# A change to a kernel

A Trainium2 kernel in raw Bass. Each change is traced through the code before it is run; then its result is given, and at the end why.

## The inputs

From the reference program:

~~~python
D_MODEL = 1024
BATCH = 1
SEQ = 512
DEPTH = 2
HEAD_DIM = 64
ROPE_DIMS = HEAD_DIM // 4
ROPE_THETA = 500000.0
Q_BLOCK = 128
CONV_W = 3
CONV_WIDTH = 512
DIFF_HEADS = 4
DIFF_V_DIM = 2 * HEAD_DIM
NSA_HEADS = 8
NSA_GROUPS = 2
NSA_HPG = NSA_HEADS // NSA_GROUPS
CMP_BLOCK = 32
CMP_STRIDE = 16
SEL_BLOCK = 64
SEL_TOPK = 16
N_LOCAL_SEL = 2
WINDOW = 512
PHI_HIDDEN = 128
BRANCH_WIDTH = 512
N_BRANCHES = 3
D_FF = 2816
ALPHA = (2 * DEPTH) ** 0.25
BETA = (8 * DEPTH) ** -0.25
LN_EPS = 1e-5
NEG = -1e30
BIG = 1e30
COL_SIZES = (CONV_WIDTH, CONV_WIDTH, CONV_WIDTH,
             DIFF_HEADS * 2 * HEAD_DIM, DIFF_HEADS * 2 * HEAD_DIM, DIFF_HEADS * DIFF_V_DIM,
             NSA_HEADS * HEAD_DIM, 6 * NSA_GROUPS * HEAD_DIM, N_BRANCHES * NSA_HEADS,
             N_BRANCHES * D_MODEL)
D_IN = sum(COL_SIZES)
SPLIT_POINTS = tuple(int(c) for c in np.cumsum(COL_SIZES)[:-1])
N_MIXERS = 2
N_A_LAYERS = (DEPTH + 1) // 2
N_B_LAYERS = DEPTH // 2
RMS_EPS = 1e-6
def setup_inputs(seed=0):
    out = dict(first_inputs(seed))
    for name, value in second_inputs(seed + 1).items():
        if name != "x":
            out[name + "_2"] = value
    return out
def setup_inputs(seed=0):
    import zlib
    import numpy as np
    out = dict(_drawn_inputs(seed))
    spreads = {}
    factors = {'diff_lambda': 2.957,
     'diff_subln': 6.569,
     'ffn_conv_b': 3.234,
     'a_gate_b_2': 8.0,
     'b_w1_2': 8.0,
     'b_w2_2': 8.0,
     'b_a0_2': 3.055,
     'b_a1_2': 3.023,
     'b_a2_2': 3.154,
     'b_gn_b_2': 8.0,
     'nsa_cmp_pos': 4.416,
     'a_conv_b_2': 3.256,
     'a_b_out_2': 3.48}
    for name, (base, spread) in spreads.items():
        noise = np.random.default_rng([zlib.crc32(name.encode()), seed]).standard_normal(out[name].shape)
        drawn = base * np.exp(spread * noise) if base else spread * noise
        out[name] = __import__('jax').numpy.asarray(drawn.astype(out[name].dtype))
    for name, factor in factors.items():
        out[name] = (out[name] * factor).astype(out[name].dtype)
    return out
~~~

## The kernel

This version passes the check below. Parts that the changes do not touch are left out, as marked.

~~~python
import concourse.bass as bass
from concourse import mybir
from concourse.alu_op_type import AluOpType as ALU
from contextlib import ExitStack
import math
import numpy as np
F32 = mybir.dt.float32
F32R = mybir.dt.float32r
ACT = mybir.ActivationFunctionType
AXX = mybir.AxisListType.X
P = 128
S = 512
D = 1024
KT = D // P
ST = S // P
DEPTH = 2
HD = 64
DH = 4
NH = 8
NG = 2
HPG = NH // NG
CMP_BLOCK, CMP_STRIDE = 32, 16
NCMP = (S - CMP_BLOCK) // CMP_STRIDE + 1
DFF = 2816
FT = DFF // P
# ... lines 26 to 28 left out
SCALE = HD ** -0.5
RING = 4
CHUNK = 8 * P
C_Z, C_DV, C_VSG, C_PHI, C_MERGE, C_WO, C_UP, C_DOWN = 28, 4, 4, 4, 36, 8, 2 * FT, 24
# ... lines 33 to 41 left out
Z_AB, Z_AC, Z_AV, Z_DQ, Z_DK, Z_NQ, Z_KC, Z_VC, Z_KS, Z_KW = 0, 4, 8, 12, 16, 20, 24, 25, 26, 27
CS_STEPS = 5
ROPE_TILES = list(range(Z_DQ, Z_NQ)) + [Z_KC, Z_KS, Z_KW] + list(range(Z_NQ, Z_KC))
NR = len(ROPE_TILES)
R_KC, R_NQ = ROPE_TILES.index(Z_KC), ROPE_TILES.index(Z_NQ)
# ... lines 47 to 49 left out
PCOL = {}
# ... lines 51 to 59 left out
for _name, _n in (("ident", P), ("rot", P), ("maskneg", P), ("mean", P), ("cmask", ST * NCMP),
                  ("cvalid", ST * NCMP), ("cos", S), ("sin", S), ("eps", 1)):
# ... lines 62 to 120 left out
UNITS = [("diff", qi, hp) for qi in range(ST) for hp in range(DH // 2)] + \
# ... lines 122 to 126 left out
U_SEL = DH // 2 * ST
U_CS = U_SEL - ST
NGATE = 3 * KT
Y_N = 12 + KT
assert NU == NGATE
B_BR = B_MERGE + NGATE
def build(nc, a, out, stop=None):
    ctx = ExitStack()
    with ctx:
        def sb(name, shape, dt=F32):
            return ctx.enter_context(nc.sbuf_tensor(name, shape, dt))
        def sem(name):
            return ctx.enter_context(nc.semaphore(name))
        ps = ctx.enter_context(nc.psum_tensor("ps", [P, 8, 512], F32))
        def both(name, shape):
            base = -(-nc.sbuf_base // 32) * 32
            whole = sb(name, shape)
# ... lines 144 to 146 left out
        sb("arena", [P, ARENA, S])
# ... lines 148 to 151 left out
        X, XL = over("X", 0, KT), over("X_lo", 0, KT, F32R)
# ... lines 153 to 156 left out
        Y, YL = over("Y", 44, 12), over("Y_lo", 44, 12, F32R)
        SCR = Y[:, 4:12, :]
        YB = over("YB", 56, ST).rearrange("p t (h d) -> p t h d", h=DH)
        YC = over("YC", 60, ST).rearrange("p t (h d) -> p t h d", h=NH)
# ... lines 161 to 164 left out
        NB = NG * NCMP
        BLK = SCR[:, 0:4, :].rearrange("p t s -> p (t s)")[:, 0:2 * 2 * 8 * NB].rearrange("p (a h e b) -> p a h e b", a=2, h=2, e=8)
        HB = SCR[0:NB, 6, 0:2 * P].rearrange("p (a h) -> p a h", a=2)
        YH = tiles(over("Y_hi_a", 28, 4, F32R), over("Y_hi", 16, 8, F32R))
        YLs = tiles(over("Y_lo_a", 44, 4, F32R), over("Y_lo_b", 24, 4, F32R), over("Y_lo_c", 36, 4, F32R))
        RS = sb("RS", [P, S])
# ... lines 171 to 179 left out
        ZL2 = over("Z_lo", 16, 28, F32R)
        HW, HL = over("H", 16, HALF), over("H_lo", 16, HALF, F32R)
        HR = over("H_hi", 16 + HALF, HALF, F32R)
        HRF = HR.bitcast(F32)
        PART = over("PART", 48, KT)
        MEMT, CST2T, RELU = over("MEM", 64, 4), over("CST2", 68, 4), over("RELU", 68, 4)
# ... lines 186 to 192 stand in the diff
        PAR = sb("PAR", [P, NPAR])
        H = sb("PHI", [P, 2, NG, NCMP])
        KCC = sb("KCC", [P, 32])
        VCC = sb("VCC", [32, NG, HD])
        CS = sb("CS", [P, ST, NH, NCMP])
        CM = sb("CM", [P, 4, ST * NH])
        AM = sb("AM", [P, 2, 4, 4])
        LAM = sb("LAM", [P, 2 * HD + 8])
        MS = sb("MS", [P, 2, ST * DH])
        LE = sb("LE", [P, 2, 2, 2, P + 2])
        def cst(name):
            c, n = CCOL[name]
            return CST[:, c:c + n]
# ... lines 206 to 215 left out
        zc = sem("zc")
        tokc = sem("tokc")
        gsig = sem("gsig")
        rot = sem("rot")
        rope = sem("rope")
        cmpin = sem("cmpin")
        cmp_step = sem("cmp_step")
        cs_step = sem("cs_step")
# ... lines 224 to 238 left out
        y_hi, y_lo = sem("y_hi"), sem("y_lo")
        const_r = sem("const_r")
# ... lines 241 to 257 left out
        JUNK = sb("JUNK", [P, 1])
        PAR2 = sb("PAR2", [P, NPAR2])
        LRU = sb("LRU", [P, 4, KT])
        MID = sb("MID", [P, 3, KT, RC])
# ... lines 262 to 271 left out
        CSF = CS[:].rearrange("p t h n -> p (t h n)")
        cos0 = CCOL["cos"][0]
        MIX = [[T[:, n, :] for n in range(KT)], [SPARE[:, n, :] for n in range(KT)]]
        TW, TA_, TG = Y[0:HD, 8, :], Y[HD:P, 8, :], Y[:, 10, :]
        AR = over("AR", 8, 2 * KT).rearrange("p (a n) s -> p a n s", a=2)
        BH, KH, VH = Y[:, 0:KT, :], Z[:, 8:16, :], Z[:, 16:24, :]
        G2W = CST[:, cos0:cos0 + D]
        LEF = LE[:].rearrange("p a b c t -> p (a b c t)")
        STAGE = Y[:, 11, :].rearrange("p (i c h t) -> p i c h t", i=2, c=RC, h=2)
        SOLVE = Z[:, 24:28, :].rearrange("p k s -> p (k s)").rearrange("p (i s t) -> p i s t", i=2, s=SUB)
        DIAG = [t.rearrange("p (h t) -> p h t", h=NHR) for t in (VSGF[:, 0:S], VSGF[:, S:2 * S], LEF[:, 0:S], LEF[:, S:2 * S])]
        X0 = Y[:, 8, :].rearrange("p (q t) -> p q t", q=QU)
        ZI = Y[:, 9, :].rearrange("p (q t) -> p q t", q=QU)
# ... lines 285 to 289 left out
        for L in range(2):
            g1 = SPARE[:, 0:2, :] if L == 0 else Z[:, 24:26, :]
            g2 = SPARE[:, 2:4, :] if L == 0 else Z[:, 26:28, :]
            xt, bktok = (SPARE[:, 4, :], SPARE[:, 5, :]) if L == 0 else (Y[:, 11, :], over("BKTOK", 72, 1)[:, 0, :])
# ... lines 294 to 325 left out
        MEM_FACTOR, MEM_FACTOR_T = SOLVE_TMP[:, 0:S2], MS[:, 0, 0:2]
# ... lines 327 to 350 left out
        rw = {k: sem(f"rw_{k}") for k in (
            "lora_a", "g2", "exp", "hat", "gram", "ext", "cut", "out0", "out1", "in", "solved", "back", "diag", "r", "prod", "bonus", "bv", "bias",
            "tr", "tok", "g1", "g1m", "x0", "g2g", "g2m", "xt0", "xt0c", "z", "zc", "xt1", "xt1c", "sh", "p", "pt", "ut", "utc", "pb",
# ... lines 354 to 359 left out
        def _(sp):
# ... lines 361 to 365 left out
            sp.dma_start(CST[:], a["cst"]).then_inc(cst_in, 16)
# ... lines 367 to 377 left out
        def _(pe):
# ... lines 379 to 435 left out
            def shift(l, i):
                pe.wait_ge(ln["dve"], (l * 2 + i) * 3 + LN_FIRST)
                mm(ps[:, 4, :], cst("mean"), X[:, 0, :], start=True, stop=True).then_inc(ln["sums"], 1)
            def sums(l, i):
                at = l * 2 + i
                pe.wait_ge(ln["dve"], at * LN_DVE + LN_SUM)
                mm(ps[:, 4, :], cst("mean"), RS[:], start=True, stop=False)
                pe.wait_ge(ln["qadd"], at * (KT - 3) + KT - 3)
                mm(ps[:, 5, :], cst("mean"), QSUM, start=True, stop=False)
            def sums_of(l, i, n):
                at, last = l * 2 + i, n == KT - 1
                pe.wait_ge(ln["xc"], at * KT + n + 1)
                ins = mm(ps[:, 4, :], cst("mean"), X[:, n, :], start=False, stop=last)
# ... lines 449 to 451 left out
                ins = mm(ps[:, 5, :], cst("mean"), SQ[n % 2], start=False, stop=last)
                if last:
                    ins.then_inc(ln["sums"], 1)
            def scores(l, u):
                kind, qi, which = UNITS[u]
                W = (qi + 1) * P
                if u > 0:
                    pe.wait_ge(at_exp, l * NU + u)
                for m in ((0, 1, 2, 3) if kind == "diff" else (0, 2, 1, 3)):
                    if kind == "diff":
                        h, o = 2 * which + m // 2, (m % 2) * HD
                        q, k = Z[o:o + HD, Z_DQ + h, qi * P:W], Z[o:o + HD, Z_DK + h, 0:W]
                    else:
                        o, r = (m // 2) * HD, 2 * which + m % 2
# ... lines 466 to 472 stand in the diff
                t = HEADS_BEFORE[u] + i
                if i == 0:
                    if kind == "diff":
                        pe.wait_ge(at_comb, l * (NU // 3) + u + 1)
                    else:
                        pe.wait_ge(at_exp, l * NU + u + 1)
                if i >= 2:
                    pe.wait_ge(at_pta, l * 2 * NU + 2 * u + i - 1)
                elif U_CS <= u < U_SEL:
                    pe.wait_ge(cs_pt, l * ST + u - U_CS + 1)
                elif u > U_SEL:
                    pe.wait_ge(at_ptd, l * 2 * (NU - U_SEL) + 2 * (u - 1 - U_SEL) + i + 1)
# ... lines 485 to 487 left out
                for kb in range(qi + 1):
                    ins = nc.tensor.transpose(ps[:, 4 + t % 2, kb * P:kb * P + P],
                                              PROB[:, (u % 2) * 4 + m, kb * P:kb * P + P], cst("ident"))
                ins.then_inc(at_tr, 1)
            def values(l, u, i):
                kind, qi, which = UNITS[u]
                t = HEADS_BEFORE[u] + i
                if i == 0:
                    if u == 0:
                        pe.wait_ge(cs_step, l * CS_STEPS + 2)
                    elif U_CS <= u < U_SEL:
# ... lines 499 to 503 left out
                else:
                    pe.wait_ge(at_ptd, l * 2 * (NU - U_SEL) + 2 * (u - U_SEL) + i - 1)
# ... lines 506 to 514 left out
            for l in range(DEPTH):
                Q = l * (CPL // RING)
                W0 = l * SPL
                first_quad(W0, 0, XH, XL, x_ready, l * 16, 2, (zc, l * C_Z), 2 if l == 0 else RING - 1)
                with pe.Fori(1, Z_DQ // RING) as i:
                    for j in range(RING):
                        pe.wait_ge(zc, l * C_Z + i * RING + (j + 1))
                        product(W0 + i * RING + j, j, j, XH, XL)
                def rotate(r0, r1):
                    for r in range(r0, r1):
                        if r > R_NQ:
                            pe.wait_ge(rope, l * NR + r - 1)
                        elif r >= 4:
                            pe.wait_ge(rope, l * NR + r - 3)
                        mm(ps[:, rot_bank(r), :], cst("rot"), Z[:, ROPE_TILES[r], :], start=True, stop=True).then_inc(rot, 1)
                pe.wait_ge(cst_in, 16)
                pe.wait_ge(const_r, 1)
                for q in range(Z_DQ // RING, C_Z // RING):
# ... lines 533 to 541 stand in the diff
                rotate(R_NQ, R_NQ + 2)
                pe.wait_ge(rope, l * NR + R_NQ)
                pe.wait_ge(cmpin, l + 1)
                for c in range(C_PHI):
                    kv, j = c // 2, (B_PHI + c) % RING
                    arrived(Q + (B_PHI + c) // RING, j)
                    for e in range(8):
# ... lines 549 to 551 left out
                rotate(R_NQ + 2, NR)
# ... lines 553 to 557 left out
                for kv in range(2):
                    ins = nc.tensor.transpose(ps[:, 6, kv * NB:kv * NB + NB], HB[:, kv, :], cst("ident")[0:NB, 0:NB])
# ... lines 560 to 562 left out
                for g in range(NG):
                    mm(ps[:, 4, g * 32:g * 32 + NCMP], par("phi_w2k"), H[:, 0, g, :], start=True, stop=True)
                    ins = mm(ps[0:NCMP, 5, g * HD:g * HD + HD], H[:, 1, g, :], par("phi_w2v"), start=True, stop=True)
# ... lines 566 to 568 left out
                for qi in range(ST):
                    for g in range(NG):
                        for r in range(HPG):
                            c = qi * P + r * 32
                            ins = mm(ps[:, 6 + g, c:c + NCMP], Z[g * HD:g * HD + HD, Z_NQ + r, qi * P:qi * P + P],
                                     KCC[g * HD:g * HD + HD, 0:NCMP], start=True, stop=True)
# ... lines 575 to 577 left out
                ins.then_inc(cs_step, 1)
                def turn_cs(u, qi):
                    pe.wait_ge(cs_step, l * CS_STEPS + 5)
                    pe.wait_ge(at_pta, l * 2 * NU + 2 * u)
                    for h in range(NH):
                        ins = nc.tensor.transpose(ps[0:NCMP, 4 + h // 4, (h % 4) * P:(h % 4) * P + P], CS[:, qi, h, :], cst("ident"))
                    ins.then_inc(cs_tr, 1)
                def values_cs(u, qi):
                    pe.wait_ge(cs_pt, l * ST + qi + 1)
                    pe.wait_ge(at_out, l * NU + u)
                    for h in range(NH):
                        e = SCR[0:NCMP, qi % 2 * 2 + h // 4, (h % 4) * P:(h % 4) * P + P]
                        ins = mm(ps[:, 6, h * HD:h * HD + HD], e, VCC[0:NCMP, h // HPG, :], start=True, stop=True)
                    ins.then_inc(cs_av, 1)
                for u in range(NU):
                    if u + 1 < NU:
                        scores(l, u + 1)
                    if U_CS <= u < U_SEL:
                        turn_cs(u, u - U_CS)
                    if u == 0:
                        pe.wait_ge(cs_step, l * CS_STEPS + 2)
# ... lines 599 to 601 left out
                    if U_CS <= u < U_SEL:
# ... lines 603 to 610 left out
                for c in range(4):
                    for t in range(ST):
                        ins = nc.tensor.transpose(ps[:, c, t * P:t * P + P], YB[:, t, c, :], cst("ident"))
# ... lines 614 to 616 left out
                for c in range(4):
                    for t in range(ST):
                        ins = nc.tensor.transpose(ps[:, 4 + c, t * P:t * P + P],
                                                  YC[:, t, 2 * c:2 * c + 2, :].rearrange("p h d -> p (h d)"), cst("ident"))
                    ins.then_inc(ytr, 1)
                def branch(b, p, c):
                    pe.wait_ge(w_lo, W0 + (n_split(B_BR) + c + 1))
                    for e in range(2):
                        n = 2 * p + e
                        pe.wait_ge(mg, l * 24 + b * 8 + n + 1)
                        for k in range(4):
                            ins = three(ps[:, n % 4, :], wh(c % RING, e * 4 + k), wl(c % RING, e * 4 + k),
                                        YH[b * 4 + k], YLs[b * 4 + k], k == 0, k == 3)
                    ins.then_inc(used, 1)
                pe.wait_ge(y_lo, l * Y_N + 8)
                for b in range(3):
                    if b == 2:
                        pe.wait_ge(y_lo, l * Y_N + 12)
                    for p in range(4):
                        branch(b, p, 4 * b + p)
                first_quad(W0 + n_split(B_WO), 0, MR, ML, y_lo, l * Y_N + 12, 1, (mg, l * 24 + 24), skewed=True)
# ... lines 638 to 669 left out
            def rms_out(i):
# ... lines 671 to 673 left out
                mm(ps[:, 5, :], cst("mean"), SQ2[(KT - 1) % 2], start=False, stop=True).then_inc(rms_var, 1)
# ... lines 675 to 686 left out
            def gemm(first, tiles, hi, lo, free, base, src, bank=0, event=None, before=None, skewed=False, second=None, third=None):
# ... lines 688 to 693 left out
                if event is not None:
                    other = (bank + RING) % 8
                    for j in range(RING):
                        if j == 1:
                            pe.wait_ge(in_add, IN_AT[event] + 1)
                            mm(ps[:, other + 3, :], cst("mean"), SQX[:, 0, :], start=True, stop=True).then_inc(rms_var, 1)
# ... lines 700 to 939 left out
                        ins = nc.tensor.transpose(ps[:, o, (2 * e + n) * P:(2 * e + n) * P + P], src[:, n0 + n, t], cst("ident"))
                ins.then_inc(rw["tr"], 1)
                for n in range(2):
                    ins = nc.tensor.transpose(ps[:, o + 1, n * P:n * P + P], VH[:, n0 + n, t], cst("ident"))
# ... lines 944 to 962 left out
                    ins = nc.tensor.transpose(ps[:, o + 2, q * P:q * P + P], X0[:, q, :], cst("ident"))
# ... lines 964 to 970 left out
            def inverse(u):
                B, o, n0, t, c = unit(u)
                pe.wait_ge(rw["xt0c"], u + 1)
                pe.wait_ge(rw["zc"], u + 1)
# ... lines 975 to 1020 left out
                    nc.tensor.transpose(ps[:, bank, n * P:n * P + P], YTOK[:, 2 * n:2 * n + 2, :].rearrange("p q i -> p (q i)"), cst("ident"))
# ... lines 1022 to 1065 left out
        def _(act):
# ... lines 1067 to 1079 left out
            def squared(l, i, n):
                at = l * 2 + i
                if n == KT - 1:
                    av(JUNK[:], cst("eps"), ACT.Sqrt)
# ... lines 1084 to 1087 left out
            def layer_norm(l, i, bias, following):
# ... lines 1089 to 1093 left out
                av(RS[:], QSUM, ACT.Sqrt, bias=cst("eps")).then_inc(s["act"], 1)
                if at == 2 * DEPTH - 1:
                    act.wait_ge(par2_in, 16)
                    for n in range(KT):
# ... lines 1098 to 1102 left out
                        av(AH[:, n, :], X[:, n, :], ACT.Copy, scale=par2("ln", n, 1)).then_inc(src_hi, 1)
# ... lines 1104 to 1109 left out
            act.sem_inc(zc, 4)
# ... lines 1111 to 1125 left out
            for l in range(DEPTH):
# ... lines 1127 to 1129 left out
                for j in range(RING):
# ... lines 1131 to 1133 left out
                    av(Z[:, j, :], ps[:, j, :], ACT.Copy).then_inc(zc, 1)
                with act.Fori(1, Z_NQ // RING) as i:
                    for j in range(RING):
                        act.wait_ge(used, C + i * RING + (j + 1))
                        ahead(Q + i, j)
                        av(Z[:, bass.ds(i * RING + j, 1), :], ps[:, j:j + 1, :], ACT.Copy).then_inc(zc, 1)
                for q, first in ((Z_NQ // RING, Z_KC), (Z_NQ // RING + 1, Z_NQ)):
                    for j in range(RING):
                        act.wait_ge(used, C + q * RING + (j + 1))
                        ahead(Q + q, j)
                        av(Z[:, first + j, :], ps[:, j, :], ACT.Copy).then_inc(zc, 1)
# ... lines 1145 to 1148 left out
                act.wait_ge(rope, l * NR + R_KC + 1)
# ... lines 1150 to 1166 left out
                av(LAM[:, 2 * HD + 2:2 * HD + 4], LAM[:, 2 * HD:2 * HD + 2], ACT.Exp).then_inc(lam_step, 1)
                def turned(u):
                    W = (UNITS[u][1] + 1) * P
                    for i in range(2):
# ... lines 1171 to 1174 left out
                        av(PT[:, t % 4, 0:W], ps[:, 4 + t % 2, 0:W], ACT.Copy).then_inc(at_pta, 1)
                def exps(u):
                    W = (UNITS[u][1] + 1) * P
# ... lines 1178 to 1180 left out
                    for m in range(4):
                        ins = av(PROB[:, (u % 2) * 4 + m, 0:W], ps[:, m, 0:W], ACT.Exp, bias=AM[:, u % 2, 1, m:m + 1],
                                 scale=SCALE, accum_out=AM[:, u % 2, 2, m:m + 1])
                    ins.then_inc(at_exp, 1)
                def gate(g):
                    act.wait_ge(used, C + B_MERGE + g + 1)
# ... lines 1187 to 1194 stand in the diff
                        act.wait_ge(cs_tr, l * ST + qi + 1)
                        if qi >= 2:
                            act.wait_ge(cs_av, l * ST + qi - 1)
# ... lines 1198 to 1211 stand in the diff
                    act.wait_ge(ytr, l * 8 + c + 1)
                    kw = {"scale": LAM[:, 2 * HD + 6:2 * HD + 7]} if c < 4 else {}
                    av(YH[4 + c], ps[:, c, :], ACT.Copy, **kw).then_inc(y_hi, 1)
                def merged_high(*tiles):
                    for n in tiles:
                        act.wait_ge(mg, l * 24 + 4 + 16 + n + 1)
                        av(MR[n], M[n], ACT.Copy).then_inc(y_hi, 1)
# ... lines 1219 to 1235 left out
                def up(i, first):
                    for e in range(2):
                        act.wait_ge(up_h, l * FT + i * 2 + (e + 1))
                        for v in range(2):
# ... lines 1240 to 1244 left out
                            av(T1[:, j, :], ps[:, j, :], ACT.Identity, bias=PAR[:, bass.ds(f + PCOL["up_b"][0], 1)],
                               scale=PAR[:, bass.ds(f + (PCOL["up_w"][0] + 2 * 2 * FT), 1)]).then_inc(up_a, 1)
# ... lines 1247 to 1267 left out
            def split_in(residual, gain, first=0, end=KT + 1):
                for n in range(first, end):
                    if n < KT:
                        act.wait_ge(xr2, residual * KT + n + 1)
                        av(AH[:, n, :], X[:, n, :], ACT.Copy, scale=gain[:, n:n + 1]).then_inc(src_hi, 1)
# ... lines 1273 to 1280 left out
            def out_tiles(first, i, gain, bank=0, bias=None):
                for n in range(KT):
# ... lines 1283 to 1286 left out
                    if bias is None:
                        squared(i, n, o)
                        av(N[:, n, :], o, ACT.Copy, scale=gain[:, n:n + 1]).then_inc(t_ready, 1)
                    else:
                        squared(i, n, o, bias=par2(bias, n, 1))
                        av(N[:, n, :], o, ACT.Identity, scale=gain[:, n:n + 1], bias=GB[:, n:n + 1]).then_inc(t_ready, 1)
# ... lines 1293 to 1310 left out
            def tail(l):
# ... lines 1312 to 1315 left out
                def values_copied(half):
                    for t in range(2):
                        av(MV[:, t, half * 512:half * 512 + 512], ps[:, 6 - 2 * half + t, :], ACT.Copy,
                           scale=MEM_FACTOR_T[:, t:t + 1]).then_inc(mv, 1)
# ... lines 1320 to 1412 left out
            for c in range(C_LRU_IN):
# ... lines 1414 to 1422 left out
                if c == 2:
                    act.wait_ge(rms_sq, 2 * KT)
                    for n in range(KT):
                        av(MN[:, n, :], MN[:, n, :], ACT.Copy, scale=par2("mem_norm", n, 1)).then_inc(mem_hi, 1)
# ... lines 1427 to 1429 left out
                if c == 10:
                    act.wait_ge(lru_rate, 1)
                    av(LRU[:, 1, :], LRU[:, 0, :], ACT.Exp, scale=-1.0).then_inc(lru_rate, 1)
# ... lines 1433 to 1451 left out
            for half in range(2):
# ... lines 1453 to 1456 left out
                for n in tiles:
                    av(Z[:, 8 + n, :], Y[:, n, :], ACT.Tanh, scale=LRU[:, 2, n:n + 1]).then_inc(lru_ea, 1)
# ... lines 1459 to 1461 left out
                for n in tiles:
                    av(N[:, n, :], Y[:, n, :], ACT.Exp, scale=LRU[:, 1, n:n + 1]).then_inc(lru_ea, 1)
                    av(Y[:, n, :], Y[:, n, :], ACT.Exp, scale=LRU[:, 3, n:n + 1]).then_inc(lru_ea, 1)
# ... lines 1465 to 1485 left out
            for n in range(KT):
# ... lines 1487 to 1490 left out
                av(VH[:, n, :], o, ACT.Square, scale=par2("k_k", n, 1)).then_inc(rkv, 1)
# ... lines 1492 to 1503 left out
            for n in range(KT):
# ... lines 1505 to 1510 left out
                av(Y[:, n, :], ps[:, 4 + n % 4, :], ACT.Sigmoid, bias=par2("a0", n, 1)).then_inc(la, 1)
            def exps(n):
# ... lines 1513 to 1517 left out
                av(Z[:, 24 + n % 4, :], N[:, n, :], ACT.Exp, scale=K0)
                av(N[:, n, :], N[:, n, :], ACT.Exp, scale=-K0)
                if n >= 2:
                    act.wait_ge(rw["hat"], n - 1)
                av(Y[:, 8 + n % 2, :], Y[:, n, :], ACT.Identity, scale=par2("k_a", n, 1), bias=GB[:, n:n + 1]).then_inc(rw["exp"], 1)
# ... lines 1523 to 1589 left out
            def below_copied(u):
# ... lines 1591 to 1596 left out
                ins.then_inc(rw["zc"], 1)
# ... lines 1598 to 1616 left out
            def output_root(u):
                act.wait_ge(rw["var"], u + 1)
                av(GN3, GN2, ACT.Sqrt, bias=par2("gn_eps"), scale=1.0 / HD).then_inc(rw["root"], 1)
# ... lines 1620 to 1632 left out
            for u in range(RU):
# ... lines 1634 to 1637 left out
                else:
                    round_chunk(B_RWO // RING, 0)
                if u >= 1:
                    output_squared(u - 1)
                solution_copied(u, upper, "ut", "utc")
                if after:
# ... lines 1644 to 1654 stand in the diff
                else:
                    round_chunk(B_RWO // RING, 2)
                if u in (1, 2):
                    bias(2 * u + 2)
                    bias(2 * u + 3)
                if u >= 1:
# ... lines 1661 to 1663 left out
            output_root(RU - 1)
# ... lines 1665 to 1672 left out
        def _(dve):
            v = nc.vector
            tt, ts, stt = v.tensor_tensor, v.tensor_scalar, v.scalar_tensor_tensor
            def remainder(lo, whole, hi, done, each=1):
                tt(lo, whole, hi, ALU.subtract).then_inc(done, each)
            def layer_norm(l, i, gain, bias, done, each):
                s, at = ln, l * 2 + i
                def less(*tiles):
                    for n in tiles:
                        tt(X[:, n, :], X[:, n, :], MEAN, ALU.subtract)
# ... lines 1683 to 1686 left out
                tt(QSUM, ps[:, 5, :], SQ[KT % 2], ALU.subtract).then_inc(s["dve"], 1)
# ... lines 1688 to 1692 left out
                for t in range(KT + 1):
# ... lines 1694 to 1698 left out
                    if t >= 1 and at == 2 * DEPTH - 1:
                        n = t - 1
                        dve.wait_ge(src_hi, HI0 + SRC["lru_in"] + n + 1)
                        stt(NL[:, n, :], X[:, n, :], par2("ln", n, 1), XHF[:, n, :], ALU.mult, ALU.subtract).then_inc(src_lo, 1)
                    elif t >= 1:
                        n = t - 1
                        dve.wait_ge(s["hi"], at * KT + n + 1)
                        stt(XL[:, n, :], X[:, n, :], par(bias, n, 1), XHF[:, n, :], ALU.add, ALU.subtract).then_inc(done, each)
            def whole_residual(l, i, ready, each, done):
# ... lines 1708 to 1719 left out
                for n in range(RING):
                    tt(X[:, n, :], X[:, n, :], SHIFT, ALU.subtract).then_inc(s["xc"], 1)
# ... lines 1722 to 1724 left out
                def ahead_of(n):
                    stt(X[:, n, :], xl[:, n, :], ALPHA, SHIFT, ALU.mult, ALU.subtract)
# ... lines 1727 to 1748 left out
            def maxima(l, u):
                W = (UNITS[u][1] + 1) * P
                dve.wait_ge(at_sc, l * NU + u + 1)
                v.tensor_reduce(AM[:, u % 2, 0, :], ps[:, 0:4, 0:W], AXX, ALU.max)
                dve.drain()
                ts(AM[:, u % 2, 1, :], AM[:, u % 2, 0, :], -SCALE, None, ALU.mult).then_inc(at_max, 1)
            def factors(l, u):
                kind, qi, which = UNITS[u]
                W = (qi + 1) * P
# ... lines 1758 to 1760 left out
                if kind == "diff":
                    ts(AM[:, u % 2, 3, 1:4:2], AM[:, u % 2, 3, 1:4:2], LAM[:, 2 * HD + 5:2 * HD + 6], None, ALU.mult)
                    dve.drain()
                    for i in range(2):
                        b = (u % 2) * 4 + 2 * i
                        ts(PROB[:, b + 1, 0:W], PROB[:, b + 1, 0:W], AM[:, u % 2, 3, 2 * i + 1:2 * i + 2], None, ALU.mult)
                    dve.drain()
                    for i in range(2):
                        b = (u % 2) * 4 + 2 * i
                        ins = stt(PROB[:, b, 0:W], PROB[:, b, 0:W], AM[:, u % 2, 3, 2 * i:2 * i + 1], PROB[:, b + 1, 0:W], ALU.mult, ALU.add)
# ... lines 1771 to 1776 left out
            def turned(l, u):
                W = (UNITS[u][1] + 1) * P
                for i in range(2, HEADS_OF[u]):
# ... lines 1780 to 1783 left out
                    v.tensor_copy(PT[:, t % 4, 0:W], ps[:, 4 + t % 2, 0:W]).then_inc(at_ptd, 1)
            def outputs(l, u):
# ... lines 1786 to 1790 left out
                else:
                    o = YC_ADD.rearrange("p (h d) -> p h d", h=HPG)
                    tt(o, ps[:, 6, 0:HPG * HD].rearrange("p (h d) -> p h d", h=HPG),
                       AM[:, u % 2, 3, :].unsqueeze(2).to_broadcast([P, HPG, HD]), ALU.mult)
                    dve.drain()
                    y = YC[:, qi].rearrange("p (g w r) d -> p w g (r d)", g=NG, w=HPG // 2)[:, which]
                    tt(y, y, YC_ADD.rearrange("p (g e) -> p g e", g=NG), ALU.add).then_inc(at_out, 1)
            for n in range(KT):
# ... lines 1799 to 1806 stand in the diff
                lam4 = par("lam").rearrange("p (a b d) -> p a b d", a=2, b=2)
                tt(LAM[:, 0:2 * HD].rearrange("p (a d) -> p a d", a=2), lam4[:, :, 0, :], lam4[:, :, 1, :], ALU.mult)
                dve.drain()
                v.tensor_reduce(LAM[:, 2 * HD:2 * HD + 2], LAM[:, 0:2 * HD].rearrange("p (a d) -> p a d", a=2), AXX, ALU.add).then_inc(lam_step, 1)
                ts(LAM[:, 2 * HD + 6:2 * HD + 7], par("subln"), par("lam_keep"), None, ALU.mult)
                dve.wait_ge(zc, l * C_Z + 4 + Z_DQ)
                for c in range(4):
                    tt(SCR[:, 4 + c, :], Z[:, Z_AC + c, :], Z[:, Z_AV + c, :], ALU.mult)
                dve.drain()
                for c in range(4):
                    ts(Y[:, c, :], SCR[:, 4 + c, :], par("conv_a", 8 + c, 1), None, ALU.mult)
                for k in (1, 0):
                    dve.drain()
                    for c in range(4):
                        y = Y[:, c, 2 - k:S]
                        stt(y, SCR[:, 4 + c, 0:S - 2 + k], par("conv_a", 4 * k + c, 1), y, ALU.mult, ALU.add)
                dve.drain()
                for c in range(4):
                    tt(Y[:, c, :], Y[:, c, :], Z[:, Z_AB + c, :], ALU.mult)
                dve.drain()
                def turn(first, end):
                    for r in range(first, end):
                        t = ROPE_TILES[r]
                        dve.wait_ge(rot, l * NR + r + 1)
                        tt(SCR[:, 4 + r % 2, :], ps[:, rot_bank(r), :], cst("sin"), ALU.mult)
                        tt(Z[:, t, :], Z[:, t, :], cst("cos"), ALU.mult)
                        dve.drain()
                        tt(Z[:, t, :], Z[:, t, :], SCR[:, 4 + r % 2, :], ALU.add).then_inc(rope, 1)
                turn(0, R_NQ)
                dve.wait_ge(kv_swap, l * 32 + 32)
                for kv in range(2):
                    for half in range(2):
                        p0 = PCOL["pos"][0] + kv * CMP_BLOCK + half * CMP_STRIDE
                        for g in range(NG):
                            for odd in range(2):
                                r = slice(odd * HD, odd * HD + HD)
                                src = Z[r, Z_KC + kv, :] if g == odd else SWAP[r, kv, :]
                                src = src.rearrange("p (n e two) -> p n e two", e=8, two=2)[:, half:half + NCMP, :, odd]
                                pos = PAR[r, p0 + odd:p0 + CMP_STRIDE:2].unsqueeze(1).to_broadcast([HD, NCMP, 8])
                                ins = tt(BLK[r, kv, half, :, g * NCMP:g * NCMP + NCMP].rearrange("p e n -> p n e"), src, pos, ALU.add)
                ins.then_inc(cmpin, 1)
                turn(R_NQ, NR)
# ... lines 1849 to 1851 left out
                for g in range(NG):
                    o = g * HD
                    v.tensor_copy(KCC[o:o + HD, 0:NCMP], ps[o:o + HD, 4, g * 32:g * 32 + NCMP])
                v.tensor_copy(VCC[0:NCMP, :, :], ps[0:NCMP, 5, 0:NG * HD].rearrange("p (g d) -> p g d", g=NG)).then_inc(cmp_step, 1)
                dve.wait_ge(lam_step, l * 2 + 2)
                tt(LAM[:, 2 * HD + 4:2 * HD + 5], LAM[:, 2 * HD + 3:2 * HD + 4], LAM[:, 2 * HD + 2:2 * HD + 3], ALU.subtract)
                dve.drain()
                tt(LAM[:, 2 * HD + 5:2 * HD + 6], LAM[:, 2 * HD + 4:2 * HD + 5], par("lam_init"), ALU.subtract)
                maxima(l, 0)
                dve.wait_ge(cs_step, l * CS_STEPS + 1)
                cm = cst("cmask").rearrange("p (t n) -> p t n", t=ST)
                cv = cst("cvalid").rearrange("p (t n) -> p t n", t=ST)
                for qi in range(ST):
                    for g in range(NG):
                        ins = tt(CS[:, qi, g * HPG:g * HPG + HPG, :],
# ... lines 1867 to 1877 stand in the diff
                    dve.drain()
                    for qi in range(ST):
                        ins = tt(CS[:, qi], CS[:, qi], cv[:, qi].unsqueeze(1).to_broadcast([P, NH, NCMP]), ALU.mult)
                    ins.then_inc(cs_step, 1)
                    v.reciprocal(CM[:, 2, :], CM[:, 1, :])
                    dve.drain()
                    dve.wait_ge(gsig, l + 1)
                    c2, c3 = [CM[:, i, :].rearrange("p (t h) -> p t h", t=ST) for i in (2, 3)]
                    tt(c3, c2, GSIG[:, :, 0, :], ALU.mult)
                def compressed_output(qi):
# ... lines 1888 to 1894 stand in the diff
                        maxima(l, u + 1)
                    if U_CS <= u < U_SEL:
# ... lines 1897 to 1909 stand in the diff
                        ybf = YB.rearrange("p t h d -> p (t h) d")
                        tt(ybf, ybf, MS[:, 1, :].unsqueeze(2).to_broadcast([P, ST * DH, P]), ALU.mult).then_inc(yb_step, 1)
                for c in range(8):
                    dve.wait_ge(y_hi, l * Y_N + 4 + c + 1)
                    hi = YH[4 + c].bitcast(F32)
                    if c < 4:
                        stt(YLs[4 + c], ps[:, c, :], LAM[:, 2 * HD + 6:2 * HD + 7], hi, ALU.mult, ALU.subtract).then_inc(y_lo, 1)
                    else:
                        remainder(YLs[4 + c], ps[:, c, :], hi, y_lo)
                def merged_low(n):
                    dve.wait_ge(y_hi, l * Y_N + 12 + n + 1)
                    remainder(ML[n], M[n], MR[n].bitcast(F32), y_lo)
# ... lines 1922 to 1937 left out
                with dve.Fori(0, C_UP // RING) as i:
                    for e in range(2):
# ... lines 1940 to 1956 left out
                        remainder(FL[:, t, :], FH[:, t, :], FHRF[:, t, :], up_h)
# ... lines 1958 to 1970 left out
            def low_of(gain, base):
                def part(n):
                    dve.wait_ge(src_hi, HI0 + base + n + 1)
                    stt(NL[:, n, :], X[:, n, :], gain[:, n:n + 1], XHF[:, n, :], ALU.mult, ALU.subtract).then_inc(src_lo, 1)
# ... lines 1975 to 1993 left out
            def remainders(lo, whole, base, first=0, end=KT):
                for n in range(first, end):
                    dve.wait_ge(src_hi, HI0 + base + n + 1)
                    remainder(lo[:, n, :], whole[:, n, :], XHF[:, n, :], src_lo)
            def gain(l, i):
                return par2("ln", (l * 6 + i) * KT, KT)
            def tail(l):
# ... lines 2001 to 2007 left out
                def maxima2(qi):
                    dve.wait_ge(m_sc, l * ST + qi + 1)
                    v.tensor_reduce(AM[:, qi % 2, 0, :], ps[:, 2 * (qi % 2):2 * (qi % 2) + 2, :].rearrange("p b (h s) -> p (b h) s", h=2),
                                    AXX, ALU.max)
# ... lines 2012 to 2014 left out
                for qi in range(ST):
# ... lines 2016 to 2021 left out
                    tt(p, p, AM[:, qi % 2, 3, :].unsqueeze(2).to_broadcast([P, MH, S2]), ALU.mult).then_inc(m_p, 1)
                for c in range(KT):
                    dve.wait_ge(src_hi, HI0 + SRC[f"o{l}"] + c + 1)
                    remainder(YL[:, c, :], ps[:, c % 4, :], XHF[:, c, :], src_lo)
# ... lines 2026 to 2060 left out
            def mem_keys(first, dst, bank):
                for i in range(C_MK // 2):
                    dve.wait_ge(used, first + 2 * i + 2)
                    tt(dst[:, 2 * i:2 * i + 2, :], ps[:, bank[i], :].rearrange("p (k s) -> p k s", k=2),
                       MEM_FACTOR.unsqueeze(1).to_broadcast([P, 2, S2]), ALU.mult).then_inc(mq, 1)
            lru_scaled(0, 1, 2, 3)
            dve.wait_ge(rms_sq, 2 * KT)
            v.tensor_reduce(MSUM, MSQ.rearrange("p k s -> p s k"), AXX, ALU.add).then_inc(mem_y, 1)
# ... lines 2069 to 2153 left out
            def mixed(m, mu, n):
                stt(MIX[m % 2][n], Y[:, n, :], par2("mu", mu * KT + n, 1), N[:, n, :], ALU.mult, ALU.add).then_inc(mix, 1)
# ... lines 2156 to 2180 left out
            def decay(n):
# ... lines 2182 to 2188 left out
                tt(N[:, n, :].rearrange("p (c t) -> p c t", c=RC), t4, t4[:, :, P // 2 - 1:P // 2].to_broadcast([P, RC, P]),
                   ALU.subtract).then_inc(cum, 1)
# ... lines 2191 to 2267 left out
            def variance(u):
                dve.wait_ge(rw["sq"], u + 1)
                v.tensor_reduce(GN2, YSQ, AXX, ALU.add).then_inc(rw["var"], 1)
# ... lines 2271 to 2293 left out
            def state(u):
# ... lines 2295 to 2305 left out
                tt(st, st, MID[:, 2, n0:n0 + 2, c:c + 1].to_broadcast([P, 2, HD]), ALU.mult).then_inc(rw["st"], 1)
# ... lines 2307 to 2345 left out
        def _(pool):
            def remainder(split, j):
                pool.wait_ge(w_hi, split + 1)
                nc.gpsimd.tensor_tensor(RL[:, j, :], ring[:, j, :], RH[:, j, :].bitcast(F32), ALU.subtract).then_inc(w_lo, 1)
# ... lines 2350 to 2359 left out
            for n in range(KT):
                pool.wait_ge(rw["ext"], n + 1)
                d = STAGE[:, n % 2].rearrange("p c h t -> p (c h) t")
                nc.gpsimd.tensor_tensor(d, d, cst2("upper").unsqueeze(1).to_broadcast([P, 2 * RC, SUB]), ALU.mult).then_inc(rw["cut"], 1)
            pool.wait_ge(rw["hat"], KT)
            nc.gpsimd.memset(X0, 0.0)
            nc.gpsimd.tensor_copy(ZI, cst("ident").unsqueeze(1).to_broadcast([P, QU, P]))
# ... lines 2367 to 2479 left out
    rot = np.zeros((P, P), f)
# ... lines 2481 to 2513 left out
~~~

## The check

Each version is built for the chip and then run in the instruction-level simulator with its race detector on. The run must end, and the outputs must be finite and agree with the reference within bounds. A version can fail by a data race, a semaphore race, a deadlock, NaN or inf, wrong values, a read of memory that it has not written, or a refusal by the build. The simulator fills memory that was never written with NaN and refuses most reads of bytes that still belong to an earlier tile.

## Change 1, to the kernel above

~~~diff
--- before.py
+++ after.py
@@ -186,7 +186,7 @@
         MEM_HI, MEM_LO = over("MEM_hi", 40, 4, F32R), over("MEM_lo", 52, 4, F32R)
         VSG = sb("VSG", [P, ST, VSG_N])
         const_base = -(-nc.sbuf_base // 32) * 32
-        CONST_R = sb("CONST_R", [P, 2 * P], F32R)
+        MASK = sb("MASK", [P, 4 * P], mybir.dt.bfloat16)
         SOLVE_TMP = nc.alloc_sbuf_tensor_at("SOLVE_TMP", [P, 2 * P], F32, offset=const_base)
         GSIG = sb("GSIG", [P, ST, 3, NH])
         CST = sb("CST", [P, NCST])
@@ -466,7 +466,7 @@
                         q, k = Z[o:o + HD, Z_NQ + r, qi * P:W], Z[o:o + HD, Z_KS + kind, 0:W]
                     mm(ps[:, m, 0:W], q, k, start=True, stop=False)
                 for m in range(4):
-                    ins = mm(ps[:, m, qi * P:W], CONST_R[:, 0:P], CONST_R[:, P:2 * P], start=False, stop=True)
+                    ins = mm(ps[:, m, qi * P:W], MASK[:, 0:P], MASK[:, P:2 * P], start=False, stop=True)
                 ins.then_inc(at_sc, 1)
             def turn(l, u, i):
                 kind, qi, which = UNITS[u]
@@ -533,9 +533,11 @@
                     for j in range(RING):
                         pe.wait_ge(zc, l * C_Z + q * RING + (j + 1))
                         product(W0 + q * RING + j, j, j, XH, XL)
+                        if q == C_Z // RING - 1 and j == 0:
+                            pe.wait_ge(zc, l * C_Z + q * RING + RING)
+                            rotate(R_KC, R_NQ)
                     if Z_DQ // RING < q < C_Z // RING - 1:
                         rotate((q - 1) * RING - Z_DQ, q * RING - Z_DQ)
-                rotate(R_KC, R_NQ)
                 pe.wait_ge(zc, l * C_Z + C_Z + 4)
                 for j in range(RING):
                     tokens(W0 + (B_VSG + j), j, j, VSG_N)
@@ -1187,8 +1189,6 @@
                     ahead(Q + (B_MERGE + g) // RING, g % RING)
                     av(GATES[g], ps[:, 7, :], ACT.Sigmoid).then_inc(sg, 1)
                 exps(0)
-                act.wait_ge(cs_step, l * CS_STEPS + 3)
-                av(CS[:], CS[:], ACT.Exp, scale=SCALE).then_inc(cs_step, 1)
                 for u in range(NU):
                     if U_CS <= u < U_SEL:
                         qi = u - U_CS
@@ -1198,14 +1198,18 @@
                         av(SCR[0:NCMP, 2 * (qi % 2):2 * (qi % 2) + 2, :], ps[0:NCMP, 4:6, :], ACT.Copy).then_inc(cs_pt, 1)
                     if u + 1 < NU:
                         exps(u + 1)
+                    if u == 1:
+                        act.wait_ge(cs_step, l * CS_STEPS + 3)
+                        av(CS[:], CS[:], ACT.Exp, scale=SCALE).then_inc(cs_step, 1)
                     turned(u)
                     gate(u)
                     if u == U_SEL + 3:
                         act.wait_ge(at_out, l * NU + U_SEL)
                         av(SCR[:, 0:4, :], YB.rearrange("p t h d -> p t (h d)"), ACT.Square).then_inc(yb_step, 1)
-                        for c in range(4):
-                            av(YH[c], Y[:, c, :], ACT.Copy).then_inc(y_hi, 1)
-                    if u == U_SEL + 5:
+                    if U_SEL + 4 <= u < U_SEL + 8:
+                        c = u - (U_SEL + 4)
+                        av(YH[c], Y[:, c, :], ACT.Copy).then_inc(y_hi, 1)
+                    if u == U_SEL + 8:
                         act.wait_ge(yb_step, l * 4 + 2)
                         av(MS[:, 1, :], MS[:, 0, :], ACT.Sqrt, bias=cst("eps"), scale=1.0 / P).then_inc(yb_step, 1)
                 for c in range(8):
@@ -1644,11 +1648,11 @@
                     x0_turned(u + 1)
                 else:
                     round_chunk(B_RWO // RING, 1)
+                if u >= 1:
+                    output_root(u - 1)
                 right_copied(u, lower, "pb", "pbc")
                 if after:
                     below_copied(u + 1)
-                if u >= 1:
-                    output_root(u - 1)
                 solution_copied(u, lower, "ub", "ubc")
                 if after:
                     inverse_copied(u + 1)
@@ -1799,8 +1803,8 @@
                 dve.wait_ge(src_hi, n + 1)
                 remainder(XL[:, n, :], X[:, n, :], XHF[:, n, :], x_ready, 2)
             dve.wait_ge(cst_in, 16)
-            v.tensor_copy(CONST_R[:, 0:P], cst("ident"))
-            v.tensor_copy(CONST_R[:, P:2 * P], cst("maskneg")).then_inc(const_r, 1)
+            v.tensor_copy(MASK[:, 0:P], cst("ident"))
+            v.tensor_copy(MASK[:, P:2 * P], cst("maskneg")).then_inc(const_r, 1)
             for l in range(DEPTH):
                 C = l * CPL
                 dve.wait_ge(par_in, l * 16 + 16)
@@ -1867,11 +1871,11 @@
                                  ps[:, 6 + g, qi * P:qi * P + P].rearrange("p (h n) -> p h n", h=HPG)[:, :, 0:NCMP],
                                  cm[:, qi].unsqueeze(1).to_broadcast([P, HPG, NCMP]), ALU.add)
                 ins.then_inc(cs_step, 1)
-                dve.drain()
                 csf = CS[:].rearrange("p t h n -> p (t h) n")
-                v.tensor_reduce(CM[:, 0, :], csf, AXX, ALU.max)
-                dve.drain()
-                tt(csf, csf, CM[:, 0, :].unsqueeze(2).to_broadcast([P, ST * NH, NCMP]), ALU.subtract).then_inc(cs_step, 1)
+                def compressed_maxima():
+                    v.tensor_reduce(CM[:, 0, :], csf, AXX, ALU.max)
+                    dve.drain()
+                    tt(csf, csf, CM[:, 0, :].unsqueeze(2).to_broadcast([P, ST * NH, NCMP]), ALU.subtract).then_inc(cs_step, 1)
                 def compressed_sums():
                     dve.wait_ge(cs_step, l * CS_STEPS + 4)
                     v.tensor_reduce(CM[:, 1, :], csf, AXX, ALU.add)
@@ -1888,7 +1892,6 @@
                     dve.wait_ge(cs_av, l * ST + qi + 1)
                     tt(YC[:, qi], ps[:, 6, :].rearrange("p (h d) -> p h d", h=NH),
                        CM[:, 3, qi * NH:qi * NH + NH].unsqueeze(2).to_broadcast([P, NH, HD]), ALU.mult).then_inc(cs_out, 1)
-                compressed_sums()
                 for u in range(NU):
                     factors(l, u)
                     if u + 1 < NU:
@@ -1897,13 +1900,18 @@
                         compressed_output(u - U_CS)
                     turned(l, u)
                     outputs(l, u)
+                    if u == 0:
+                        compressed_maxima()
+                    if u == 2:
+                        compressed_sums()
                     if u == U_SEL + 4:
                         dve.wait_ge(yb_step, l * 4 + 1)
                         v.tensor_reduce(MS[:, 0, :], SCR[:, 0:4, :].rearrange("p t (h d) -> p (t h) d", h=DH), AXX, ALU.add).then_inc(yb_step, 1)
-                        for c in range(4):
-                            dve.wait_ge(y_hi, l * Y_N + c + 1)
-                            remainder(YLs[c], Y[:, c, :], YH[c].bitcast(F32), y_lo)
-                    if u == U_SEL + 6:
+                    if U_SEL + 5 <= u < U_SEL + 9:
+                        c = u - (U_SEL + 5)
+                        dve.wait_ge(y_hi, l * Y_N + c + 1)
+                        remainder(YLs[c], Y[:, c, :], YH[c].bitcast(F32), y_lo)
+                    if u == U_SEL + 9:
                         dve.wait_ge(yb_step, l * 4 + 3)
                         v.reciprocal(MS[:, 1, :], MS[:, 1, :])
                         dve.drain()
~~~

### Trace

1. Hunks in order.
 - (a) `CONST_R` (F32R, 256 wide) becomes `MASK` (bf16, 512 wide); `SOLVE_TMP` stays at `const_base`.
 - (b) The mask matmul in `scores` reads `MASK`; banks 0-3, `at_sc`.
 - (c) `rotate(R_KC, R_NQ)` moves between products j=0 and j=1 of the last quad, with a `zc` wait; `rot`, `rope`.
 - (d) ACT's Exp over `CS` moves from before the unit loop to u==1; `cs_step`.
 - (e) ACT's `YH[c]` copies spread over u=12..15, Sqrt moves to u=16; `y_hi`, `yb_step`.
 - (f) `output_root(u-1)` moves ahead of `right_copied(u, lower)`; `rw["var"]`, `rw["root"]`.
 - (g) DVE fills `MASK`; `const_r`.
 - (h) DVE's maximum and subtraction on `CS` become `compressed_maxima` after u=0, `compressed_sums` goes after u=2, one `dve.drain()` leaves.
 - (i) DVE's `YLs[c]` remainders spread over u=13..16, the reciprocal moves to u=17.

2. Space and operands of (a), (b), (g). 256 × 4 = 1024 bytes and 512 × 2 = 1024 bytes, so the footprint is equal, and the 1024-byte `SOLVE_TMP` covers the same range. Are unwritten bytes read? `MASK[:, 0:P]` and `MASK[:, P:2 * P]` are both filled by `tensor_copy` before `const_r`, and PE has `pe.wait_ge(const_r, 1)` before any scores. The second half is never read in the printed lines. Both matmul operands are bf16 and the output is fp32 `ps`, so accumulation stays fp32; each matmul has a uniform pair. Identity is exact in bf16. Bf16 has fp32's exponent range, so a large negative finite mask remains one, and its rounding cannot matter after the exponential. The body of `mm` is left out; it already receives F32 and F32R operands.

3. (c), quad order. `Z_DQ // RING` = 3 and `C_Z // RING` = 7, so q runs 3..6. ACT writes tiles 24..27 for q=5 and 20..23 for q=6. `ROPE_TILES` is 12..19, then 24, 26, 27, then 20..23: R_KC=8, R_NQ=11. Does the moved rotation read tiles not yet written? `act.sem_inc(zc, 4)` starts the count at 4. After q=5's four copies the count is 28l + 4 + 24 = 28l + 28. The new wait is 28l + 24 + 4 = 28l + 28, so tiles 24, 26 and 27 exist.

4. (c), cycle. Could ACT's q=5 copies need products j=1..3 of q=6? They wait `used, C + 20 + j + 1`, all q=5 products, already issued. Product j=3 of q=6 waits for the same 28l+28 anyway. Rotations 8, 9, 10 wait `rope` at 11l' style counts of r-3 = 5, 6, 7 above l·NR; NR is 15. DVE reaches those through `turn(0, R_NQ)` on rotations 0..7, issued for q=4 and q=5. DVE's preceding wait is `zc` at 28l+16, satisfied earlier. No edge returns to the blocked products.

5. (c), banks. `rot_bank` is left out. In the earlier code these rotations ran with q=6's results still in banks 0-3, before `pe.wait_ge(zc, l * C_Z + C_Z + 4)`; rotations 0..7 likewise sit between quads. The `r - 3` wait spells four rotating banks, each released by DVE's `rope` four rotations before. The products use banks 0-3. The printed waits cover the reuse at the new position as well, since they are inside `rotate`. DVE turns `Z[:, 24]`, 26, 27 while ACT writes 20..23: disjoint.

6. (d), (h) `cs_step`. Per layer: PE gives 1, DVE's mask add 2, the subtraction 3, ACT's Exp 4, DVE's multiplication 5. DVE trip u=0: `factors(0)`, `maxima(1)`, `turned(0)`, `outputs(0)`, then the subtraction to 3. `outputs(0)` needs PE's values, which need ACT's `turned(0)`; ACT does that in trip 0, before waiting for 3 in trip 1. PE's u=0 wait for 2 is met by the mask add, ahead of the loop.

7. ACT trip u=1: `exps(2)` first, needing `maxima(2)` from DVE trip 1. That needs `scores(2)`, which waits `at_exp` for units 0 and 1 only; `factors(1)` needs `exps(1)`. So `exps(2)` runs, then the wait for 3 is met from DVE trip 0, and Exp gives 4. DVE trip 1 finishes after ACT's `turned(1)`, which follows. DVE trip 2 then reads 4 and raises 5. PE first asks for 5 in `turn_cs` at u = U_CS = 4. No cycle appears, and DVE trip 2 is not waiting for PE trip 4.

8. The removed drain. The Trainium skill's vector engine page warns that a same-engine read after write is not safe without an explicit ordering. `CS` is written by the mask add and read by `compressed_maxima`'s reduction. Between them, `factors(0)` is a diff unit with `dve.drain()` twice in print, and `maxima(1)` drains too. The lambda value `LAM[:, 2 * HD + 5]` used in `factors(0)` is followed by `maxima(l, 0)`, whose drain lies between. CM row 0 is drained before the subtraction. CM row 3, written after u=2, is first read in `compressed_output` at u=4, after `factors(3)` drains. All close.

9. `gsig`: `compressed_sums` waits `gsig, l + 1`, now later on DVE. A later wait for an earlier signal cannot create a cycle here, as DVE formerly passed it before its first unit. In layer 1 PE's first increment follows its own wait for 5 in layer 0, so counts do not mix.

10. (e), (i). U_SEL=8. ACT u=11: Square, `yb_step` 1. DVE u=12: reduction, 2. ACT u=16: Sqrt, 3. DVE u=17: reciprocal and product, 4. Each wait finds its increment in an earlier trip of the other engine. `y_hi` 1..4 come at ACT u=12..15; DVE waits for 1..4 at u=13..16. ACT's trip 12 end depends on `maxima(13)` in DVE trip 12, before DVE's wait in trip 13. Similarly to trip 15/16. The increments 5..12 follow the loop (NU = 24), so order in `y_hi` and `y_lo` is kept.

11. Memory of (e), (i). `YH[0:4]` is arena 28..31; the diff queries, if `Z` starts at 16, end with unit 7, and ACT has waited `at_out` for 8 units at u=11. `YLs[0:4]` is arena 44..47, the bytes of `Y[:, 0:4]`: each remainder overwrites the tile that ACT copied, after the matching `y_hi`. Delay until u=16 leaves `Y[:, 0:4]` live longer; these bytes had to hold `YLs` already, so no gate tile can have been placed there. `SCR[:, 0:4]`, which is `Y[:, 4:8]`, keeps its Square at u=11 and reduction at u=12. YB's scaling at u=17 still precedes the transposes after the loop.

12. (f). `output_root(u-1)` waits `rw["var"]` ≥ u, raised by `variance(u-1)`, which waits `sq` from `output_squared(u-1)` earlier in the same ACT trip. Would DVE reach `variance(u-1)` only after ACT's `right_copied(u, lower)` or `below_copied(u+1)`? The DVE unit loop is left out, so that order cannot be read. The printed variance needs only `sq`, and the `zc` of `below_copied` goes to PE's `inverse`. `GN3` is rewritten after the same `var` wait as before. The risk remains an unseen order, not a found fault.

13. Weighing. No printed line yields a race, an unwritten read or a cycle. The riskiest new access is the `CS` reduction without its drain, closed by `dve.drain()` in `factors` and `maxima`. The residual risk is the hidden DVE order behind `output_root`. The forecast is a pass.

Verdict before the run: it passes the check (chance of passing: 84 in 100).

### Result

The version passed the check. It also gave the right result on a Trainium2 chip.

## Why change 1 passed

A near version failed with a data race:

~~~text
RaceCondition: Single-core race (core 0)
READ(Z_54) without proper synchronization with prior op WRITE(Z_54) which is Activation instruction #58, but this READ is only synchronized with Activation instructions through #55.
Prior Instruction I-14679 : ACT Activation out=[dt.float32@Z_54_set+13312:[[14336, 128], [1, 512]]] in=[dt.float32@ps_set+1024:[[4096, 128], [1, 512]], 0, 1, 0] func=ActivationFunctionType.Copy  update:S[zc]++1
[cut]
~~~

From that version to this one:

~~~diff
--- before.py
+++ after.py
@@ -535,4 +535,5 @@
                         product(W0 + q * RING + j, j, j, XH, XL)
                         if q == C_Z // RING - 1 and j == 0:
+                            pe.wait_ge(zc, l * C_Z + q * RING + RING)
                             rotate(R_KC, R_NQ)
                     if Z_DQ // RING < q < C_Z // RING - 1:
~~~

The easiest place to break is the early `rotate(R_KC, R_NQ)`, which now stands after the first product of the last quad. It reads Z tiles 24, 26 and 27.

ACT writes those tiles in the q=5 pass as `Z[:, first + j, :]` with `first` = `Z_KC` = 24. `act.sem_inc(zc, 4)` starts the count at 4 and 20 copies precede that pass. In layer 0, tile 24 therefore makes the count 25, tile 26 makes it 27 and tile 27 makes it 28.

At j=0 of q=6, the product's own wait asks only for 24 + 1 = 25. That covers tile 24 and no later one. The added line `pe.wait_ge(zc, l * C_Z + q * RING + RING)` asks for 28, so all four copies are complete before any of the three rotations.

The near version lacks exactly that line. Its message names an ACT Copy into Z at offset 13312 = 26 × 512, from `ps` at 1024 = 2 × 512. That is tile 26 from bank 2, the j=2 copy. The cut message does not name the reader; it is likely the rotation matmul r=9, since `ROPE_TILES[9]` is 26.

Before the change, the rotations stood after all four products, whose last wait (j=3) already asked for 28. The deciding rule, that a read needs a wait covering another engine's write, comes from the code's counts and the message.

The trace in hindsight. The forecast was right. Step 3 decided it: it counted `zc` to 28l + 28 and matched that to the new wait, and step 4 found that the wait closes no cycle. One phrase in step 4 is false: "11l' style counts". With NR = 15, the waits are 15l + 5, 15l + 6 and 15l + 7. Step 5 inferred the banks of the rotations, because `rot_bank` is left out; the run found no conflict there. Step 11 rested on "if Z starts at 16", and step 12 on a DVE unit loop that is left out; the pass shows no fault at either place. Step 13 ranked a different access as riskiest, yet step 3 had already closed the one that broke in the near version.

To carry over. When a reader moves up between steps that each wait on a rising count, recount which writes the wait now in front of it covers. Here the count of 25 covered one tile, and the three rotations needed 28.
